# A change to a kernel

A Trainium2 kernel in raw Bass. Each change is traced through the code before it is run; then its result is given, and at the end why.

## The inputs

From the reference program:

~~~python
D_MODEL = 2048
BATCH = 1
SEQ = 256
DEPTH = 1
CHUNK = 64
Q_BLOCK = 128
ROPE_THETA = 10000.0
EPS = 1e-6
DA_HEADS = 8
DA_HEAD_DIM = 128
DA_V_DIM = 2 * DA_HEAD_DIM
DA_QK_WIDTH = DA_HEADS * 2 * DA_HEAD_DIM
DA_WIDTH = DA_HEADS * DA_V_DIM
RW_HEAD_DIM = 64
RW_HEADS = D_MODEL // RW_HEAD_DIM
RW_WIDTH = RW_HEADS * RW_HEAD_DIM
RW_DECAY_RANK = max(32, int(round(math.sqrt(D_MODEL) * 1.8 / 32)) * 32)
RW_AAA_RANK = max(32, int(round(math.sqrt(D_MODEL) * 1.8 / 32)) * 32)
RW_GATE_RANK = max(32, int(round(0.6 * D_MODEL ** 0.8 / 32)) * 32)
RW_GN_EPS = 1e-5 * RW_HEAD_DIM
RW_TOTAL = 3 * RW_WIDTH + RW_DECAY_RANK + RW_AAA_RANK + RW_GATE_RANK
D_FF = -(-8 * D_MODEL // (3 * 256)) * 256
OFF_DA_Q = 0
OFF_DA_K = OFF_DA_Q + DA_QK_WIDTH
OFF_DA_V = OFF_DA_K + DA_QK_WIDTH
OFF_RW = OFF_DA_V + DA_WIDTH
OFF_GATE = OFF_RW + RW_TOTAL
N_IN = OFF_GATE + 2 * D_MODEL
HEAD_DIM = 64
S5_CH = D_MODEL // 4
S5_GROUP = 16
S5_NG = S5_CH // S5_GROUP
S5_P = 64
NSA_KV = 4
def setup_inputs(seed=0):
    out = dict(first_inputs(seed))
    for name, value in second_inputs(seed + 1).items():
        if name != "x":
            out[name + "_2"] = value
    return out
def setup_inputs(seed=0):
    import zlib
    import numpy as np
    out = dict(_drawn_inputs(seed))
    spreads = {}
    factors = {'b_gate': 8.0,
     'rw_w_up': 4.356,
     'rw_k_k': 8.106,
     'rw_ln_b': 8.0,
     's5_lambda_re_2': 64.0,
     's5_lambda_im_2': 64.0,
     's5_log_dt_2': 64.0,
     's5_b_re_2': 64.0,
     's5_b_im_2': 64.0,
     's5_c_re_2': 64.0,
     's5_c_im_2': 64.0,
     's5_b_glu_2': 64.0,
     'nsa_cmp_pos_2': 35.389,
     'rel_bias_2': 6.234,
     'ffn_conv_b_2': 34.545,
     'ln_g_2': 8.275,
     'ln_b_2': 8.452}
    for name, (base, spread) in spreads.items():
        noise = np.random.default_rng([zlib.crc32(name.encode()), seed]).standard_normal(out[name].shape)
        drawn = base * np.exp(spread * noise) if base else spread * noise
        out[name] = __import__('jax').numpy.asarray(drawn.astype(out[name].dtype))
    for name, factor in factors.items():
        out[name] = (out[name] * factor).astype(out[name].dtype)
    return out
~~~

## The kernel

This version passes the check below. Parts that the changes do not touch are left out, as marked.

~~~python
import math
from contextlib import ExitStack
import numpy as np
import concourse.bass as bass
from concourse import mybir
F32 = mybir.dt.float32
ALU = mybir.AluOpType
ACT = mybir.ActivationFunctionType
AX = mybir.AxisListType
P = 128
D = 2048
T = 256
DB = D // P
D_FF = 5632
FB = D_FF // P
DA_HEADS = 8
# ... lines 17 to 19 left out
RW_HEADS = 32
RW_TILES = RW_HEADS // 2
C = 64
# ... lines 23 to 31 left out
RING = 4
SLOT = 16 * 256
# ... lines 34 to 47 left out
        self.name, self.units, self.slots, self.blocks, self.layout = name, units, slots, blocks, layout
        self.slot, self.bank, self.store = slot, bank, store
def plan():
    slot = bank = store = 0
    out = {}
    for name, units, slots, blocks, layout in STAGES:
# ... lines 54 to 58 left out
PLAN, N_SLOTS, N_STORED = plan()
# ... lines 60 to 100 left out
    half = 64
# ... lines 102 to 122 left out
NSA_CONST_W = _at
# ... lines 124 to 142 left out
def build(nc, t_in, t_out):
    ctx = ExitStack()
    with ctx:
        def sb(name, shape):
            return ctx.enter_context(nc.sbuf_tensor(name, shape, F32))
# ... lines 148 to 150 left out
        def sem(name):
            if name not in sems:
                sems[name] = ctx.enter_context(nc.semaphore(name))
            return sems[name]
        ring = sb("weight_ring", [P, RING, SLOT])
        xT = sb("xT", [P, DB, T])
        hT = sb("hT", [P, DB, T])
        yT = sb("yT", [P, DB, T])
        ostage = sb("out_stage", [P, RING, 512])
# ... lines 160 to 163 left out
        psg = [ctx.enter_context(nc.psum_tensor(f"product_bank{i}", [P, 512], F32)) for i in range(4)]
# ... lines 165 to 174 left out
        def carve(*widths, at=0):
            out = []
            for w in widths:
                out.append(arena[:, at:at + w])
                at += w
            assert at <= ARENA, at
            return out
        units = scratch("units", [N_STORED, P, 512])
# ... lines 183 to 188 left out
        w_ready = [sem(f"weight_slot{s}_ready") for s in range(RING)]
        w_used = sem("weight_slots_used")
        bank_free = [sem(f"product_bank{s}_free") for s in range(4)]
        stored = [sem(f"out_stage{s}_stored") for s in range(RING)]
        def stream_weights(sp):
            for s in range(RING):
                sp.dma_start(ring[:, s, :], weights[s, :, :]).then_inc(w_ready[s], 16)
            turns = N_SLOTS // RING
            with sp.Fori(1, turns) as i:
                for s in range(RING):
                    g = sp.snap(i * RING + s)
                    used = sp.snap(i * RING + (s - RING + 1))
                    sp.wait_ge(w_used, used)
                    sp.dma_start(ring[:, s, :], weights[bass.ds(g, 1), :, :].rearrange("o p n -> p (o n)"))\
                        .then_inc(w_ready[s], 16)
# ... lines 204 to 209 stand in the diff
                if st.units % 4 or st.units // 4 - first < 2 or st.slots < 1:
                    for u in range(st.units):
# ... lines 212 to 219 left out
        def wait(eng, s, value):
            if not isinstance(value, int) or value > 0:
                eng.wait_ge(s, value)
        def products(pe, name, src, ready=None, count=1):
            st = PLAN[name]
            if ready:
                pe.wait_ge(sem(ready), count)
            per_slot = max(1, int(1 / st.slots))
            slots = int(max(1, st.slots))
            def unit(i, j):
                b = (st.bank + j) % 4
                bank = psg[b]
                wait(pe, bank_free[b], i + (st.bank + j) // 4)
                for n in range(slots):
                    q = st.slot + (j // per_slot) * slots + n
                    s = q % RING
                    if j % per_slot == 0:
                        pe.wait_ge(w_ready[s], 16 * slots * i + 16 * (q // RING + 1))
                    cols = 256 * per_slot
                    w = ring[:, s, 0:st.blocks * cols].rearrange("p (k n) -> p k n", n=cols)
                    w = w[:, :, (j % per_slot) * 256:(j % per_slot) * 256 + 256]
                    for half in range(2):
                        for k in range(st.blocks):
                            kk = n * st.blocks + k
                            if st.layout == "T":
                                lhs, rhs = w[:, k, half * P:half * P + P], src[:, kk, :]
                            else:
                                lhs, rhs = src[:, kk, half * P:half * P + P], w[:, k, :]
                            out = bank[:, half * T:half * T + T]
                            first = kk == 0 and (slots == 1 or half == 0)
                            mm = pe.matmul(out, lhs, rhs, start=first, stop=kk == slots * st.blocks - 1,
                                           skip_group_check=slots > 1)
# ... lines 252 to 257 stand in the diff
        def store_units(act, name):
            st = PLAN[name]
            def unit(i, j):
                b, o = (st.bank + j) % 4, (st.store + j) % RING
                unit_done(act, st, i, j)
                wait(act, stored[o], 16 * i + 16 * ((st.store + j) // RING))
                act.activation(ostage[:, o, :], psg[b][:, :], ACT.Copy).then_inc(bank_free[b], 1)
                act.wait_ge(bank_free[b], i + (st.bank + j) // 4 + 1)
                row = i * 4 + (st.store + j)
# ... lines 267 to 272 stand in the diff
            for o in range(RING):
                wait(eng, stored[o], 16 * ((end - o + RING - 1) // RING))
# ... lines 275 to 292 left out
        def rms_act(act, tag, src, ready=None):
# ... lines 294 to 305 left out
        def rms_dve(dve, tag, src, gain, dst, add_to=None, done=None):
# ... lines 307 to 351 left out
        def into_y(act, name):
            st = PLAN[name]
            def unit(i, j):
                b = (st.bank + j) % 4
                unit_done(act, st, i, j)
                act.activation(yT[:, 2 * j:2 * j + 2, :], psg[b][:, :].rearrange("p (h t) -> p h t", h=2),
                               ACT.Copy).then_inc(bank_free[b], 1)
# ... lines 359 to 362 left out
        (rw["wl"], rw["al"], rw["gl"], rw["pack"], rw["p"], rw["x"], rw["sg"], rw["a"], rw["g"], rw["kk"],
         rw["sq"], rw["nrm"], rw["cum"], rw["cumex"], rw["Pex"], rw["Pin"], rw["Pinv"], rw["kka"], rw["Bt"],
         rw["kp"], rw["Kt"], rw["AR"], rw["rk"], rw["bonus"], rw["rows"], rw["GB"], rw["GK"], rw["d"]) = carve(
            256, 256, 512, 2 * RW_PW, 2 * 3 * 257, 768, 256, 256, 256, 256,
            256, 256, 256, 256, 256, 256, 256, 256, 256,
            256, 256, 512, 256, 256, 768, 512, 512, 256, at=4096)
# ... lines 369 to 374 stand in the diff
        def rw1_pool(pool):
# ... lines 376 to 378 left out
            pool.dma_start(arena[:, 4096:4096 + 512], units[lo, :, :]).then_inc(sem("lora_loaded"), 16)
            pool.dma_start(rw["gl"], units[lo + 1, :, :]).then_inc(sem("lora_loaded"), 16)
            for b in range(RW_TILES):
                s = b % 2
                if b >= 2:
                    pool.wait_ge(sem("rw1_tile_done"), b - 1)
# ... lines 385 to 394 left out
        def rw1_dve(dve):
# ... lines 396 to 398 left out
            for n, (buf, mu) in enumerate([(rw["wl"], "mu_wl"), (rw["al"], "mu_al"),
# ... lines 400 to 405 left out
                last = dve.scalar_tensor_tensor(buf, rw["d"], misc(mu), buf, ALU.mult, ALU.add)
            last.then_inc(sem("lora_mixed"), 1)
            dve.wait_ge(sem("rw_prev_zero"), 1)
            dve.wait_ge(sem("lora_ready"), 1)
            def tile(i, s):
# ... lines 411 to 417 stand in the diff
                    dve.tensor_tensor(t, rwx[:, s, c, 0:256], rwx[:, s, c, 1:257], ALU.subtract)
                dve.drain()
                for c, (x, mu) in enumerate([(xr, "mu_r"), (xk, "mu_k"), (xv, "mu_v")]):
                    t = [rw["d"], rw["kka"], rw["kp"]][c]
# ... lines 422 to 427 stand in the diff
                dve.drain()
# ... lines 429 to 434 left out
                dve.wait_ge(sem("rw1_norm"), b1)
# ... lines 436 to 442 left out
                dve.wait_ge(sem("rw1_powers"), b1)
# ... lines 444 to 447 left out
                dve.tensor_tensor(ar[:, :, 1, :], v3(xr), v3(rw["Pin"]), ALU.mult)
# ... lines 449 to 454 stand in the diff
                m = const("gram_mask").unsqueeze(1).to_broadcast([P, 2, 128])
                for head in range(2):
                    for kind, dst in enumerate([rw["GB"], rw["GK"]]):
                        two = lambda v: v.rearrange("p (u n) -> p u n", u=2)
# ... lines 459 to 469 stand in the diff
            act.activation(rw["gl"], rw["gl"], ACT.Sigmoid).then_inc(sem("lora_ready"), 1)
            def keep_tile(i, s):
                b1 = 2 * i + s + 1
                act.wait_ge(sem("rw1_tile_done"), b1)
                act.wait_ge(sem("rw1_rows"), b1)
                row = 2 * i + s
                dst = keep[row, :, :] if isinstance(i, int) else keep[bass.ds(row, 1), :, :].rearrange("o p n -> p (o n)")
                for name, src in [("AR", rw["AR"]), ("rows", rw["rows"]), ("GK", rw["GK"]),
                                  ("bonus", rw["bonus"]), ("g", rw["g"]), ("PC", PC_out)]:
                    a, z = KEEP_AT[name]
                    act.dma_start(dst[:, a:z], src).then_inc(sem("rw1_keeps"), 16)
                a, z = KEEP_AT["GBR"]
                gb = rw["GB"].rearrange("p (u w t) -> p u w t", u=4, w=2)
                act.dma_start(dst[:, a:z].rearrange("p (u t) -> p u t", u=4), gb[:, :, 1, :]).then_inc(sem("rw1_keeps"), 16)
                for par in range(2):
                    base = 8 * row if isinstance(i, int) else 8 * row
                    src = gb[64 * par:64 * par + 64, :, 0, :]
                    lu = l_units.rearrange("(b u par) (s t) -> b par s u t", u=4, par=2, s=C)
# ... lines 488 to 497 stand in the diff
                act.wait_ge(sem("rw1_lora_g"), b1)
# ... lines 499 to 521 stand in the diff
                b1 = 2 * i + s + 1
                pe.wait_ge(sem(f"rw1_in{s}"), 64 * i + 64)
                if not (isinstance(i, int) and i == 0 and s == 0):
                    pe.wait_ge(sem("rw1_rows"), b1 - 1)
                    pe.wait_ge(sem("rw1_tile_done"), b1 - 1)
                    pe.wait_ge(sem("rw1_bonus"), b1 - 1)
                pe.matmul(pm[3][:, 0:256], rwp[0:LORA, s, 0:P], rw["wl"][0:LORA, :], start=True, stop=True)
                pe.matmul(pm[3][:, 256:512], rwp[0:LORA, s, P:2 * P], rw["al"][0:LORA, :], start=True, stop=True)\
                    .then_inc(sem("rw1_lora_w"), 1)
# ... lines 531 to 536 stand in the diff
                pe.wait_ge(sem("rw1_norm"), b1)
# ... lines 538 to 543 stand in the diff
                        n = 2 * q + half
                        if n == 4:
                            pe.wait_ge(sem("rw1_bonus"), b1)
                        out = pm[3][:, n * P:n * P + P] if n < 4 else pm[0][:, (n - 4) * P:(n - 4) * P + P]
                        mm = pe.transpose(out, src[:, half * P:half * P + P], const("identity"))
                mm.then_inc(sem("rw1_turned"), 1)
                for kind, src in enumerate([rw["Bt"], rw["Kt"]]):
                    for c in range(NCH):
                        for head in range(2):
                            j = slice(64 * head, 64 * head + 64)
                            u = 2 * kind + c // 2
                            mm = pe.matmul(pm[1 + head][64 * (c % 2):64 * (c % 2) + 64, u * 128:u * 128 + 128],
# ... lines 556 to 572 stand in the diff
            dve.drain()
            dve.memset(inv_M[:, 0:C * C:C + 1], 1.0)
            dve.wait_ge(sem("inv_in"), 16)
            dve.drain()
            for t in range(1, C):
                tmp = inv_tmp[:, 0:t * t].rearrange("p (c s) -> p c s", c=t)
                dve.tensor_tensor(tmp, M[:, 0:t, 0:t],
                                  L[:, 0:t, t:t + 1].rearrange("p s o -> p o s").to_broadcast([P, t, t]), ALU.mult)
# ... lines 581 to 586 stand in the diff
            act.dma_start(m_units, inv_M).then_inc(sem("inv_stored"), 16)
        GT = 4
# ... lines 589 to 592 left out
        obT = yT
        def kept(name, g):
            a, z = KEEP_AT[name]
# ... lines 596 to 601 stand in the diff
                for g in range(GT):
                    b = GT * n + g
# ... lines 604 to 610 left out
        def rw2_pe(pe):
            def group(n):
                pe.wait_ge(sem("rw2_in"), rw2_steps(n))
                for c in range(NCH):
# ... lines 615 to 621 left out
                    def by_rows(terms):
                        seen = set()
                        for rows in (0, 1):
                            if rows:
                                pe.drain()
                            for r, quadrant, out, lhs, rhs in terms:
                                if r == rows:
                                    last = pe.matmul(out, lhs, rhs, start=quadrant not in seen, stop=True,
# ... lines 630 to 633 left out
                    for g, head in heads:
                        h, j, u = 2 * g + head, slice(64 * head, 64 * head + 64), 2 * head + c // 2
                        out = pm[0][tb, h * 64:h * 64 + 64]
# ... lines 637 to 648 stand in the diff
                        out = pm[3][j, g * 64:g * 64 + 64]
                        pe.matmul(out, row(0, g, head), r2_U[tb, h * 64:h * 64 + 64], start=True, stop=False)
                        mm = pe.matmul(out, row(1, g, head), row(2, g, head), start=False, stop=True)
                    mm.then_inc(sem("rw2_S_sum"), 1)
# ... lines 653 to 655 left out
                    for g, head in heads:
                        h, j, u = 2 * g + head, slice(64 * head, 64 * head + 64), 2 * head + c // 2
                        out = pm[2][j, g * 64:g * 64 + 64]
                        terms.append((head, head, out, r2_S[j, g * 64:g * 64 + 64],
                                      kept("AR", g)[j, c * 128 + 64:c * 128 + 128]))
# ... lines 661 to 675 stand in the diff
                    k = NCH * n + c
# ... lines 677 to 698 stand in the diff
                if n:
# ... lines 700 to 713 left out
                for pair in range(GT // 2):
# ... lines 715 to 725 left out
                    for h in range(2):
# ... lines 727 to 732 left out
                        dve.tensor_tensor(d, d, kept("bonus", g), ALU.add)
# ... lines 734 to 745 stand in the diff
        LAM = small[:, 20:22]
        def da_pool(pool):
            stage_stored(pool, "v")
            for h in range(DA_HEADS):
                s = h % 2
# ... lines 751 to 757 stand in the diff
            pe.wait_ge(sem("lam_in"), 1)
            pe.matmul(pm[0][:, 0:2], const("ones"), da_st[:, 0:2], start=True, stop=True).then_inc(sem("lam_sum"), 1)
            pe.wait_ge(sem("lam_done"), 1)
            def head(i, s):
                h1 = 2 * i + s + 1
                pe.wait_ge(sem(f"da_in{s}"), 48 * i + 48)
# ... lines 764 to 779 stand in the diff
                    pe.matmul(pm[3][:, e * T:e * T + T], v[:, 0, e * P:e * P + P], da_pt[:, 0:256], start=True, stop=False)
# ... lines 781 to 794 stand in the diff
            dve.tensor_tensor(LAM[:, 0:1], da_st[:, 3:4], da_st[:, 2:3], ALU.subtract)
# ... lines 796 to 799 left out
            def head(i, s):
# ... lines 801 to 810 left out
# ... lines 811 to 816 stand in the diff
# ... lines 817 to 832 left out
                for qb, (a, z) in enumerate([(0, 256), (256, 384)]):
# ... lines 834 to 839 stand in the diff
                for e in range(2):
                    o = oaT[:, 2 * h + e, :] if isinstance(h, int) else \
                        arena[:, bass.ds(h * 512 + e * 256, 256)]
# ... lines 843 to 856 stand in the diff
                    for m in range(2):
                        n = 2 * qb + m
# ... lines 859 to 909 stand in the diff
            st = PLAN["ffn_in"]
            def unit(i, j):
# ... lines 912 to 916 left out
                act.activation(silu[:, j % 4, :], psg[b][:, 0:T], ACT.Silu).then_inc(sem("ffn_silu"), 1)
# ... lines 918 to 980 left out
        def s5_dve(dve):
# ... lines 982 to 1058 left out
            for i in range(ST):
# ... lines 1060 to 1081 left out
                S = s5_t[:, 3072 + 512 * (i % 2):3072 + 512 * (i % 2) + 512]
# ... lines 1083 to 1100 left out
        def s5_pe(pe):
# ... lines 1102 to 1110 left out
            for i in range(ST):
# ... lines 1112 to 1117 left out
                S = s5_t[:, 3072 + 512 * (i % 2):3072 + 512 * (i % 2) + 512]
# ... lines 1119 to 1164 left out
                pe.wait_ge(sem("attn_head_done"), SB_AT + h + 1)
# ... lines 1166 to 1177 left out
                act.activation(hT[r, 4 + b, :], pm[2][r, 0:256], ACT.Copy).then_inc(sem("attn_head_done"), 1)
# ... lines 1179 to 1193 left out
        NH, NG, NCMP = 16, 4, 15
        (n_q, n_kd, n_v, n_kcs, n_bias, n_BC, n_g, n_oc) = carve(2048, 2048, 1024, 2 * 1028, 768, 480, 96, NSA_CONST_W)
        at = 2048 + 2048 + 1024 + 2056 + 768 + 480 + 96 + NSA_CONST_W
# ... lines 1197 to 1210 left out
            pool.wait_ge(sem("attn_head_done"), SB_AT + SB_HEADS)
# ... lines 1212 to 1234 left out
                    pool.wait_ge(sem("attn_head_done"), NSA_AT_HEAD + h - 1)
# ... lines 1236 to 1298 left out
                pe.wait_ge(sem("attn_head_done"), NSA_AT_HEAD + h + 1)
# ... lines 1300 to 1332 left out
                act.activation(hT[r, 8 + b, :], pm[0][r, 0:256], ACT.Copy).then_inc(sem("attn_head_done"), 1)
# ... lines 1334 to 1409 left out
                pe.wait_ge(sem("attn_head_done"), XA_AT + h + 1)
# ... lines 1411 to 1421 left out
                act.activation(xoT[:, h, :], pm[2][:, 0:T], ACT.Copy).then_inc(sem("attn_head_done"), 1)
# ... lines 1423 to 1461 left out
        def conv_dve(dve):
# ... lines 1463 to 1466 left out
            def unit(i, j):
# ... lines 1468 to 1472 left out
                U, V = cvu[:, j % 4, :, :], cvt[:, j % 2, :, :]
# ... lines 1474 to 1479 left out
                for h in range(2):
                    last = dve.scalar_tensor_tensor(V[:, h, :], U[:, h, 0:256], col(h, 0), V[:, h, :], ALU.mult, ALU.add)
                dve.drain().then_inc(sem("conv_done"), 1)
                dve.nop().then_inc(sem("conv_read"), 1)
# ... lines 1484 to 1489 left out
            with dve.Fori(1, st.units // 4) as i:
                for j in range(4):
# ... lines 1492 to 1497 stand in the diff
        @block.gpsimd
        def _(pool):
# ... lines 1500 to 1507 stand in the diff
            sb_pool(pool)
# ... lines 1509 to 1515 left out
        def _(pe):
            pe.wait_ge(sem("consts_loaded"), 16)
# ... lines 1518 to 1531 stand in the diff
            products(pe, "ffn_in", hT, ready="ffn_in")
            products(pe, "ffn_out", fT, ready="ffn_ready")
# ... lines 1534 to 1553 left out
        def _(act):
# ... lines 1555 to 1566 stand in the diff
            rms_act(act, "ffn_pre", xT[:, :, :], ready="x_mixed")
# ... lines 1568 to 1585 left out
# ... lines 1586 to 1595 stand in the diff
            ffn_dve(dve)
            rms_dve(dve, "ffn_post", yT[:, :, :], "g_ffn_post", yT[:, :, :], add_to=xT[:, :, :], done="block1_done")
# ... lines 1598 to 1605 left out
def slots_of(w, blocks, cols=256):
    rows, n = w.shape
    parts = rows // (P * blocks)
# ... lines 1609 to 1620 left out
    parts = {n: slots_of(w[:, a:b], 16) for n, (a, b) in cols.items()}
# ... lines 1622 to 1667 left out
    lora, gate_cols = w_in[:, 12288:12736], w_in[:, 12736:16832]
    lora = np.concatenate([padded(lora[:, 0:96], P), padded(lora[:, 96:192], P), lora[:, 192:448]], 1)
    interleave = lambda w: np.stack([w[:, :D_FF].reshape(D, FB, P), w[:, D_FF:].reshape(D, FB, P)], 2).reshape(D, 2 * D_FF)
    parts = {
        "rkv": slots_of(rwkv, 16), "lora": slots_of(lora, 16),
        "qk": slots_of(np.concatenate([da_q, da_k], 1), 16), "v": slots_of(da_v, 16),
        "gates": slots_of(gate_cols, 16), "branch_a": slots_of(i["w_branch_a"][0], 16),
        "branch_b": slots_of(i["w_branch_b"][0], 16), "out": slots_of(i["w_out"][0], 16),
        "ffn_in": slots_of(interleave(i["w_ffn_in"][0]), 16), "ffn_out": slots_of(i["w_ffn_out"][0], 11),
# ... lines 1677 to 1731 left out
~~~

## The check

Each version is built for the chip and then run in the instruction-level simulator with its race detector on. The run must end, and the outputs must be finite and agree with the reference within bounds. A version can fail by a data race, a semaphore race, a deadlock, NaN or inf, wrong values, a read of memory that it has not written, or a refusal by the build. The simulator fills memory that was never written with NaN and refuses most reads of bytes that still belong to an earlier tile.

## Change 1, to the kernel above

~~~diff
--- before.py
+++ after.py
@@ -204,6 +204,17 @@
             for g in range(turns * RING, N_SLOTS):
                 sp.wait_ge(w_used, g - RING + 1)
                 sp.dma_start(ring[:, g % RING, :], weights[g, :, :]).then_inc(w_ready[g % RING], 16)
+        def run(steps):
+            for _ in steps:
+                pass
+        def weave(products_, mixer, every):
+            for n, _ in enumerate(mixer):
+                for _ in range(every(n) if callable(every) else every):
+                    next(products_, None)
+            run(products_)
+        def chain(*parts):
+            for part in parts:
+                yield from part
         def groups(eng, st):
             def over(body):
                 first = 1 if (st.bank < 4 or st.slot < RING) else 0
@@ -252,6 +263,26 @@
                     if j % per_slot == per_slot - 1:
                         mm.then_inc(w_used, 1)
             groups(pe, st)(unit)
+        def quarters(pe, name, src, ready=None, count=1):
+            st = PLAN[name]
+            if ready:
+                pe.wait_ge(sem(ready), count)
+            for u in range(st.units):
+                b, s = (st.bank + u) % 4, (st.slot + u) % RING
+                wait(pe, bank_free[b], (st.bank + u) // 4)
+                pe.wait_ge(w_ready[s], 16 * ((st.slot + u) // RING + 1))
+                w = ring[:, s, :].rearrange("p (k n) -> p k n", n=256)
+                for half in range(2):
+                    for k in range(16):
+                        if st.layout == "T":
+                            lhs, rhs = w[:, k, half * P:half * P + P], src[:, k, :]
+                        else:
+                            lhs, rhs = src[:, k, half * P:half * P + P], w[:, k, :]
+                        mm = pe.matmul(psg[b][:, half * T:half * T + T], lhs, rhs, start=k == 0, stop=k == 15)
+                        if k == 7 or (k == 15 and half == 0):
+                            yield
+                mm.then_inc(w_used, 1)
+                yield
         def unit_done(eng, st, i, j):
             slots, per_slot = int(max(1, st.slots)), max(1, int(1 / st.slots))
             eng.wait_ge(w_used, i * 4 * slots + st.slot + (j // per_slot + 1) * slots)
@@ -267,6 +298,19 @@
                 act.dma_start(units[bass.ds(row, 1), :, :].rearrange("o p n -> p (o n)") if not isinstance(row, int)
                               else units[row, :, :], ostage[:, o, :]).then_inc(stored[o], 16)
             groups(act, st)(unit)
+        def store_quarters(act, name):
+            st = PLAN[name]
+            for u in range(st.units):
+                yield
+                yield
+                yield
+                b, o = (st.bank + u) % 4, (st.store + u) % RING
+                unit_done(act, st, 0, u)
+                wait(act, stored[o], 16 * ((st.store + u) // RING))
+                act.activation(ostage[:, o, :], psg[b][:, :], ACT.Copy).then_inc(bank_free[b], 1)
+                act.wait_ge(bank_free[b], (st.bank + u) // 4 + 1)
+                act.dma_start(units[st.store + u, :, :], ostage[:, o, :]).then_inc(stored[o], 16)
+                yield
         def stage_stored(eng, name):
             st = PLAN[name]
             end = st.store + st.units
@@ -369,6 +413,7 @@
         rwp = rw["pack"].rearrange("p (s n) -> p s n", s=2)
         rwx = rw["p"].rearrange("p (s c n) -> p s c n", s=2, c=3)
         PC_out = small[:, 8:12]
+        KEPT = 16 * 9
         def rwkv_unit(u):
             st = PLAN["rkv"]
             return units[st.store + u, :, :]
@@ -411,7 +456,7 @@
                 b1 = 2 * i + s + 1
                 dve.wait_ge(sem(f"rw1_in{s}"), 64 * i + 64)
                 if not (isinstance(i, int) and i == 0 and s == 0):
-                    dve.wait_ge(sem("rw1_kept"), b1 - 1)
+                    dve.wait_ge(sem("rw1_keeps"), KEPT * (b1 - 1))
                 dx = rw["GB"]
                 for c, (x, mu) in enumerate([(xr, "mu_r"), (xk, "mu_k"), (xv, "mu_v")]):
                     t = [rw["d"], rw["kka"], rw["kp"]][c]
@@ -422,6 +467,7 @@
                     last = dve.scalar_tensor_tensor(x, t, pcol(s, mu), rwx[:, s, c, 1:257], ALU.mult, ALU.add)
                 dve.drain()
                 dve.tensor_scalar(rw["kk"], xk, pcol(s, "k_k"), None, ALU.mult).then_inc(sem("rw1_kk_raw"), 1)
+                yield
                 dve.wait_ge(sem("rw1_sigmoids"), b1)
                 dve.tensor_scalar(rw["sg"], rw["sg"], -math.exp(-0.5), None, ALU.mult)
                 dve.tensor_scalar(rw["kp"], rw["a"], -1.0, pcol(s, "k_a"), ALU.add, ALU.mult)
@@ -449,6 +495,7 @@
                 dve.tensor_tensor(rw["Bt"], rw["kka"], rw["Pinv"], ALU.mult)
                 dve.tensor_tensor(rw["Kt"], rw["kp"], rw["Pinv"], ALU.mult)
                 dve.tensor_copy(PC_out, rw["Pin"][:, C - 1:T:C]).then_inc(sem("rw1_operands"), 1)
+                yield
                 dve.wait_ge(sem("rw1_bonus_sum"), b1)
                 dve.tensor_tensor(rw["bonus"], pm[0][:, 256:512], xv, ALU.mult).then_inc(sem("rw1_bonus"), 1)
                 dve.wait_ge(sem("rw1_grams"), b1)
@@ -459,11 +506,9 @@
                         last = dve.tensor_tensor(two(dst[:, 256 * head:256 * head + 256]),
                                                  two(pm[1 + head][:, 256 * kind:256 * kind + 256]), m, ALU.mult)
                 last.then_inc(sem("rw1_tile_done"), 1)
-            tile(0, 0)
-            tile(0, 1)
-            with dve.Fori(1, RW_TILES // 2) as i:
-                tile(i, 0)
-                tile(i, 1)
+                yield
+            for b in range(RW_TILES):
+                yield from tile(b // 2, b % 2)
         def rw1_act(act):
             act.wait_ge(sem("lora_mixed"), 1)
             act.activation(rw["wl"], rw["wl"], ACT.Tanh)
@@ -488,10 +533,10 @@
                     d = lu[row, par, :, :, :] if isinstance(i, int) else \
                         lu[bass.ds(row, 1), par, :, :, :].rearrange("o s u t -> s (o u) t")
                     act.dma_start(d, src).then_inc(sem("rw1_keeps"), 16)
-                act.wait_ge(sem("rw1_keeps"), 16 * 9 * b1)
-                act.nop().then_inc(sem("rw1_kept"), 1)
             def tile(i, s):
                 b1 = 2 * i + s + 1
+                if b1 > 1:
+                    act.wait_ge(sem("rw1_keeps"), KEPT * (b1 - 1))
                 act.wait_ge(sem("rw1_lora_w"), b1)
                 act.activation(rw["sg"], pm[3][:, 0:256], ACT.Sigmoid, bias=pcol(s, "w0"))
                 act.activation(rw["a"], pm[3][:, 256:512], ACT.Sigmoid, bias=pcol(s, "a0"))
@@ -499,23 +544,23 @@
                 act.activation(rw["g"], pm[1][:, 0:256], ACT.Copy).then_inc(sem("rw1_sigmoids"), 1)
                 act.wait_ge(sem("rw1_kk_raw"), b1)
                 act.activation(rw["sq"], rw["kk"], ACT.Square).then_inc(sem("rw1_kk_sq"), 1)
+                yield
                 act.wait_ge(sem("rw1_kk_sum"), b1)
                 act.activation(rw["nrm"], pm[0][:, 0:256], ACT.Sqrt).then_inc(sem("rw1_norm"), 1)
                 act.wait_ge(sem("rw1_cum"), b1)
                 act.activation(rw["Pex"], rw["cumex"], ACT.Exp)
                 act.activation(rw["Pin"], rw["cum"], ACT.Exp)
                 act.activation(rw["Pinv"], rw["cum"], ACT.Exp, scale=-1.0).then_inc(sem("rw1_powers"), 1)
+                yield
                 act.wait_ge(sem("rw1_turned"), b1)
                 r = rw["rows"].rearrange("p (q n) -> p q n", q=6)
                 act.activation(r[:, 0:4, :], pm[3][:, 0:512].rearrange("p (q n) -> p q n", q=4), ACT.Copy)
                 act.activation(r[:, 4:6, :], pm[0][:, 0:256].rearrange("p (q n) -> p q n", q=2), ACT.Copy)\
                     .then_inc(sem("rw1_rows"), 1)
                 keep_tile(i, s)
-            tile(0, 0)
-            tile(0, 1)
-            with act.Fori(1, RW_TILES // 2) as i:
-                tile(i, 0)
-                tile(i, 1)
+                yield
+            for b in range(RW_TILES):
+                yield from tile(b // 2, b % 2)
         def rw1_pe(pe):
             pe.wait_ge(sem("lora_ready"), 1)
             def tile(i, s):
@@ -531,6 +576,7 @@
                 pe.matmul(pm[1][:, 0:256], rwp[:, s, 2 * P:3 * P], rw["gl"][:, 0:256], start=True, stop=False)
                 pe.matmul(pm[1][:, 0:256], rwp[:, s, 3 * P:4 * P], rw["gl"][:, 256:512], start=False, stop=True)\
                     .then_inc(sem("rw1_lora_g"), 1)
+                yield
                 pe.wait_ge(sem("rw1_kk_sq"), b1)
                 pe.matmul(pm[0][:, 0:256], const("head_ones"), rw["sq"], start=True, stop=True)\
                     .then_inc(sem("rw1_kk_sum"), 1)
@@ -538,6 +584,7 @@
                 pe.wait_ge(sem("rw1_cum"), b1)
                 pe.matmul(pm[0][:, 256:512], const("head_ones"), rw["rk"], start=True, stop=True)\
                     .then_inc(sem("rw1_bonus_sum"), 1)
+                yield
                 pe.wait_ge(sem("rw1_operands"), b1)
                 for q, src in enumerate([rw["Bt"], rw["Kt"], xv]):
                     for half in range(2):
@@ -556,17 +603,16 @@
                                            src[j, c * C:c * C + C], rw["AR"][j, c * 128:c * 128 + 128],
                                            start=True, stop=True)
                 mm.then_inc(sem("rw1_grams"), 1)
-            tile(0, 0)
-            tile(0, 1)
-            with pe.Fori(1, RW_TILES // 2) as i:
-                tile(i, 0)
-                tile(i, 1)
-        inv_L, inv_M, inv_tmp = carve(C * C, C * C, C * C, at=4096)
+                yield
+            for b in range(RW_TILES):
+                yield from tile(b // 2, b % 2)
+        inv_L, inv_M = carve(C * C, C * C, at=4096)
+        inv_tmp = yT[:, :, :].rearrange("p b t -> p (b t)")
         def inv_pool(pool):
-            pool.wait_ge(sem("rw1_kept"), RW_TILES)
+            pool.wait_ge(sem("rw1_keeps"), KEPT * RW_TILES)
             pool.dma_start(inv_L, l_units).then_inc(sem("inv_in"), 16)
         def inv_dve(dve):
-            dve.wait_ge(sem("rw1_kept"), RW_TILES)
+            dve.wait_ge(sem("rw1_keeps"), KEPT * RW_TILES)
             L = inv_L.rearrange("p (s t) -> p s t", s=C)
             M = inv_M.rearrange("p (c t) -> p c t", c=C)
             dve.memset(inv_M, 0.0)
@@ -581,6 +627,7 @@
                 dve.drain()
                 last = dve.reduce_sum(M[:, 0:t, t:t + 1], tmp, AX.X)
                 dve.drain()
+                yield
             dve.nop().then_inc(sem("inv_done"), 1)
         def inv_act(act):
             act.wait_ge(sem("inv_done"), 1)
@@ -596,6 +643,7 @@
             return r2k[:, g, a:z]
         def rw2_pool(pool):
             pool.wait_ge(sem("inv_stored"), 16)
+            pool.wait_ge(sem("attn_head_done"), DA_HEADS)
             for n in range(RW_TILES // GT):
                 if n:
                     pool.wait_ge(sem("rw2_group_done"), n)
@@ -637,12 +685,14 @@
                         terms.append((head, par, out, kept("AR", g)[j, c * 128:c * 128 + 64], r2_S[j, g * 64:g * 64 + 64]))
                         terms.append((par, par, out, kept("GK", g)[tb, u * 128:u * 128 + 64], row(2, g, head)))
                     by_rows(terms).then_inc(sem("rw2_X_sum"), 1)
+                    yield
                     pe.wait_ge(sem("rw2_X"), k + 1)
                     for g, head in heads:
                         h, u = 2 * g + head, 2 * head + c // 2
                         mm = pe.matmul(pm[1][tb, h * 64:h * 64 + 64], r2m[tb, g, u, :],
                                        r2_X[tb, h * 64:h * 64 + 64], start=True, stop=True)
                     mm.then_inc(sem("rw2_U_sum"), 1)
+                    yield
                     pe.wait_ge(sem("rw2_U"), k + 1)
                     for g, head in heads:
                         h, j = 2 * g + head, slice(64 * head, 64 * head + 64)
@@ -661,15 +711,18 @@
                         terms.append((par, head, out, r2_U[tb, h * 64:h * 64 + 64], kept("GBR", g)[tb, u * 64:u * 64 + 64]))
                         terms.append((par, head, out, row(2, g, head), kept("GK", g)[tb, u * 128 + 64:u * 128 + 128]))
                     by_rows(terms).then_inc(sem("rw2_Y_sum"), 1)
+                    yield
                 for pair in range(GT // 2):
                     q = (GT // 2) * n + pair
                     pe.wait_ge(sem("rw2_Y"), NCH * (n + 1))
                     pe.matmul(pm[0][:, :], const("head_mean"), r2_Y[:, pair * 512:pair * 512 + 512], start=True, stop=True)\
                         .then_inc(sem("rw2_mean"), 1)
+                    yield
                     pe.wait_ge(sem("rw2_sq"), q + 1)
                     pe.matmul(pm[1][:, :], const("head_mean"), r2_sq, start=True, stop=True).then_inc(sem("rw2_var"), 1)
+                    yield
             for n in range(RW_TILES // GT):
-                group(n)
+                yield from group(n)
         def rw2_act(act):
             def group(n):
                 for c in range(NCH):
@@ -677,22 +730,27 @@
                     tb = slice(64 * (c % 2), 64 * (c % 2) + 64)
                     act.wait_ge(sem("rw2_X_sum"), k + 1)
                     act.activation(r2_X[tb, :], pm[0][tb, :], ACT.Copy).then_inc(sem("rw2_X"), 1)
+                    yield
                     act.wait_ge(sem("rw2_U_sum"), k + 1)
                     act.activation(r2_U[tb, :], pm[1][tb, :], ACT.Copy).then_inc(sem("rw2_U"), 1)
+                    yield
                     act.wait_ge(sem("rw2_Y_sum"), k + 1)
                     if n and c == 0:
                         act.wait_ge(sem("rw2_group_done"), n)
                     act.activation(r2_Y.rearrange("p (g t) -> p g t", g=GT)[:, :, c * C:c * C + C],
                                    pm[2][:, 0:256].rearrange("p (g t) -> p g t", g=GT), ACT.Copy)\
                         .then_inc(sem("rw2_Y"), 1)
+                    yield
                 for pair in range(GT // 2):
                     q = (GT // 2) * n + pair
                     act.wait_ge(sem("rw2_centred"), q + 1)
                     act.activation(r2_sq, r2_d, ACT.Square).then_inc(sem("rw2_sq"), 1)
+                    yield
                     act.wait_ge(sem("rw2_var"), q + 1)
                     act.activation(r2_sq, pm[1][:, :], ACT.Sqrt, bias=small[:, 2:3]).then_inc(sem("rw2_root"), 1)
+                    yield
             for n in range(RW_TILES // GT):
-                group(n)
+                yield from group(n)
         def rw2_dve(dve):
             def group(n):
                 dve.wait_ge(sem("rw2_in"), rw2_steps(n))
@@ -734,12 +792,13 @@
                         dve.drain()
                         last = dve.tensor_tensor(obT[:, b, :], d, kept("g", g), ALU.mult)
                 last.then_inc(sem("rw2_group_done"), 1)
+                yield
             for n in range(RW_TILES // GT):
-                group(n)
+                yield from group(n)
         SB_AT, NSA_AT_HEAD, XA_AT = DA_HEADS, DA_HEADS + 8, DA_HEADS + 8 + 16
         NSA_SOFT_AT, XA_SOFT_AT = DA_HEADS, DA_HEADS + 16
         oaT = arena[:, 0:4096].rearrange("p (b t) -> p b t", b=DB)
-        DA_AT = 4096
+        DA_AT = 12288
         (da_in, da_q, da_k, da_t, da_s, da_p, da_pt, da_sq, da_r, da_st) = carve(
             2 * 1536, 512, 512, 512, 768, 384, 384, 512, 256, 16, at=DA_AT)
         dain = da_in.rearrange("p (s c n) -> p s c n", s=2, c=3)
@@ -751,7 +810,7 @@
                 if h >= 2:
                     pool.wait_ge(sem("attn_head_done"), h - 1)
                 elif h == 0:
-                    pool.wait_ge(sem("rw2_group_done"), RW_TILES // GT)
+                    pool.wait_ge(sem("rw1_keeps"), KEPT * RW_TILES)
                 for c, row in enumerate([PLAN["qk"].store + h, PLAN["qk"].store + 8 + h, PLAN["v"].store + h]):
                     pool.dma_start(dain[:, s, c, :], units[row, :, :]).then_inc(sem(f"da_in{s}"), 16)
         def da_pe(pe):
@@ -764,16 +823,19 @@
                 pe.matmul(pm[0][:, :], const("rotate"), dain[:, s, 0, :], start=True, stop=True)
                 pe.matmul(pm[1][:, :], const("rotate"), dain[:, s, 1, :], start=True, stop=True)\
                     .then_inc(sem("da_rotated"), 1)
+                yield
                 pe.wait_ge(sem("da_roped"), h1)
                 for m in range(2):
                     q, k = da_q[:, m * T:m * T + T], da_k[:, m * T:m * T + T]
                     pe.matmul(pm[m][:, 0:256], q[:, P:T], k, start=True, stop=True)
                     mm = pe.matmul(pm[m][:, 256:384], q[:, 0:P], k[:, 0:P], start=True, stop=True)
                 mm.then_inc(sem("attn_scores"), 1)
+                yield
                 pe.wait_ge(sem("attn_probs"), h1)
                 pe.transpose(pm[2][:, 0:128], da_p[:, 256:384], const("identity"))
                 pe.transpose(pm[2][:, 128:256], da_p[:, 0:128], const("identity"))
                 pe.transpose(pm[2][:, 256:384], da_p[:, 128:256], const("identity")).then_inc(sem("attn_turned"), 1)
+                yield
                 pe.wait_ge(sem("attn_pt"), h1)
                 for e in range(2):
                     v = dain[:, s, 2, :].rearrange("p (h e) -> p h e", h=2)
@@ -781,14 +843,15 @@
                     mm = pe.matmul(pm[3][:, e * T + P:e * T + T], v[:, 1, e * P:e * P + P], da_pt[:, 256:384],
                                    start=False, stop=True)
                 mm.then_inc(sem("attn_out"), 1)
+                yield
                 pe.wait_ge(sem("da_sq"), h1)
                 pe.matmul(pm[2][:, 0:256], const("ones"), da_sq[:, 0:256], start=True, stop=False)
                 pe.matmul(pm[2][:, 0:256], const("ones"), da_sq[:, 256:512], start=False, stop=True)\
                     .then_inc(sem("da_sq_sum"), 1)
+                yield
                 pe.wait_ge(sem("attn_head_done"), h1)
-            with pe.Fori(0, DA_HEADS // 2) as i:
-                head(i, 0)
-                head(i, 1)
+            for h in range(DA_HEADS):
+                yield from head(h // 2, h % 2)
         def da_dve(dve):
             dve.tensor_tensor(da_st[:, 0:2], misc("lam_q"), misc("lam_k"), ALU.mult).then_inc(sem("lam_in"), 1)
             dve.wait_ge(sem("lam_exp"), 1)
@@ -811,6 +874,7 @@
                 dve.drain()
                 dve.tensor_tensor(da_q, da_q, da_t, ALU.add)
                 dve.tensor_tensor(da_k, da_k, da_sq, ALU.add).then_inc(sem("da_roped"), 1)
+                yield
                 dve.wait_ge(sem("attn_scores"), h1)
                 S = da_s.rearrange("p (m n) -> p m n", m=2)
                 for m in range(2):
@@ -834,6 +898,9 @@
                     last = dve.scalar_tensor_tensor(da_p[:, a:z], S[:, 1, a:z], da_st[:, 12 + qb:13 + qb], da_t[:, a:z],
                                                     ALU.mult, ALU.add)
                 last.then_inc(sem("attn_probs"), 1)
+                yield
+                yield
+                yield
                 dve.wait_ge(sem("da_root"), h1)
                 dve.reciprocal(da_r, da_r)
                 dve.drain()
@@ -843,14 +910,15 @@
                     last = dve.scalar_tensor_tensor(o, pm[3][:, e * T:e * T + T], da_st[:, 14 + e:15 + e], da_r,
                                                     ALU.mult, ALU.mult)
                 last.then_inc(sem("attn_head_done"), 1)
-            with dve.Fori(0, DA_HEADS // 2) as i:
-                head(i, 0)
-                head(i, 1)
+                yield
+            for h in range(DA_HEADS):
+                yield from head(h // 2, h % 2)
         def da_act(act):
             act.wait_ge(sem("lam_sum"), 1)
             act.activation(da_st[:, 2:4], pm[0][:, 0:2], ACT.Exp).then_inc(sem("lam_exp"), 1)
             def head(i, s):
                 h1 = 2 * i + s + 1
+                yield
                 act.wait_ge(sem("attn_max"), h1)
                 S = da_s.rearrange("p (m n) -> p m n", m=2)
                 for qb, (a, z) in enumerate([(0, 256), (256, 384)]):
@@ -859,51 +927,67 @@
                         act.activation(S[:, m, a:z], S[:, m, a:z], ACT.Exp, scale=float(P) ** -0.5,
                                        bias=da_st[:, 4 + n:5 + n], accum_out=da_st[:, 8 + n:9 + n])
                 act.drain().then_inc(sem("attn_exp"), 1)
+                yield
                 act.wait_ge(sem("attn_turned"), h1)
                 act.activation(da_pt, pm[2][:, 0:384], ACT.Copy).then_inc(sem("attn_pt"), 1)
+                yield
                 act.wait_ge(sem("attn_out"), h1)
                 act.activation(da_sq, pm[3][:, :], ACT.Square).then_inc(sem("da_sq"), 1)
+                yield
                 act.wait_ge(sem("da_sq_sum"), h1)
                 act.activation(da_r, pm[2][:, 0:256], ACT.Sqrt, scale=1.0 / 256, bias=small[:, 1:2])\
                     .then_inc(sem("da_root"), 1)
-            with act.Fori(0, DA_HEADS // 2) as i:
-                head(i, 0)
-                head(i, 1)
+                yield
+            for h in range(DA_HEADS):
+                yield from head(h // 2, h % 2)
         gates = arena[:, 4096:4096 + 8192].rearrange("p (b t) -> p b t", b=32)
-        mixT = hT
+        mixT = hT[:, :, :]
         def gates_pool(pool):
             stage_stored(pool, "gates")
-            pool.wait_ge(sem("attn_head_done"), DA_HEADS)
+            pool.wait_ge(sem("rw2_group_done"), RW_TILES // GT)
             st = PLAN["gates"]
             for n in range(16):
                 pool.dma_start(gates[:, 2 * n:2 * n + 2, :].rearrange("p b t -> p (b t)"), units[st.store + n, :, :])\
-                    .then_inc(sem("gates_in"), 16)
+                    .then_inc(sem(f"gates_in{n // 8}"), 16)
+        def branch_a_act(act):
+            st = PLAN["branch_a"]
+            act.wait_ge(w_used, PLAN["gates"].slot + 16)
+            for u in range(8):
+                yield
+                yield
+                yield
+                b = (st.bank + u) % 4
+                unit_done(act, st, 0, u)
+                act.activation(mixT[:, 2 * u:2 * u + 2, :], psg[b][:, :].rearrange("p (h t) -> p h t", h=2), ACT.Copy)\
+                    .then_inc(bank_free[b], 1)
+                yield
+            act.drain().then_inc(sem("branch_a_ready"), 1)
         def gates_dve(dve):
-            dve.wait_ge(sem("gates_in"), 256)
             b = params[:, 16 * NORMS.index("b_gate_a"):16 * NORMS.index("b_gate_a") + 32]
-            dve.tensor_tensor(gates, gates, b.unsqueeze(2).to_broadcast([P, 32, T]), ALU.add)\
-                .then_inc(sem("gates_biased"), 1)
+            for w in range(2):
+                g = gates[:, 16 * w:16 * w + 16, :]
+                dve.wait_ge(sem(f"gates_in{w}"), 128)
+                dve.tensor_tensor(g, g, b[:, 16 * w:16 * w + 16].unsqueeze(2).to_broadcast([P, 16, T]), ALU.add)\
+                    .then_inc(sem("gates_biased"), 1)
             dve.wait_ge(sem("gates_open"), 1)
-            dve.wait_ge(w_used, PLAN["gates"].slot + 16)
-            for name in ("branch_a", "branch_b"):
-                st = PLAN[name]
-                for u in range(8):
-                    b = (st.bank + u) % 4
-                    unit_done(dve, st, 0, u)
-                    mix = mixT[:, 2 * u:2 * u + 2, :]
-                    ps = psg[b][:, :].rearrange("p (h t) -> p h t", h=2)
-                    if name == "branch_a":
-                        last = dve.tensor_tensor(mix, ps, gates[:, 2 * u:2 * u + 2, :], ALU.mult)
-                        last.then_inc(bank_free[b], 1)
-                    else:
-                        g = gates[:, 16 + 2 * u:16 + 2 * u + 2, :]
-                        dve.tensor_tensor(g, ps, g, ALU.mult).then_inc(bank_free[b], 1)
-                        dve.drain()
-                        last = dve.tensor_tensor(mix, mix, g, ALU.add)
+            dve.wait_ge(sem("branch_a_ready"), 1)
+            dve.tensor_tensor(mixT, mixT, gates[:, 0:16, :], ALU.mult)
+            dve.wait_ge(sem("gates_open"), 2)
+            st = PLAN["branch_b"]
+            for u in range(8):
+                b = (st.bank + u) % 4
+                unit_done(dve, st, 0, u)
+                mix = mixT[:, 2 * u:2 * u + 2, :]
+                g = gates[:, 16 + 2 * u:16 + 2 * u + 2, :]
+                dve.tensor_tensor(g, psg[b][:, :].rearrange("p (h t) -> p h t", h=2), g, ALU.mult).then_inc(bank_free[b], 1)
+                dve.drain()
+                dve.tensor_tensor(mix, mix, g, ALU.add)
             dve.drain().then_inc(sem("mix_ready"), 1)
         def gates_act(act):
-            act.wait_ge(sem("gates_biased"), 1)
-            act.activation(gates, gates, ACT.Sigmoid).then_inc(sem("gates_open"), 1)
+            for w in range(2):
+                g = gates[:, 16 * w:16 * w + 16, :]
+                act.wait_ge(sem("gates_biased"), w + 1)
+                act.activation(g, g, ACT.Sigmoid).then_inc(sem("gates_open"), 1)
         fT = arena[:, 0:FB * T].rearrange("p (b t) -> p b t", b=FB)
         silu = carve(4 * T, at=16384)[0].rearrange("p (s t) -> p s t", s=4)
         def ffn_act(act):
@@ -1492,6 +1576,13 @@
                     unit(i, j)
             dve.drain().then_inc(sem("conv_ready"), 1)
         block = ctx.enter_context(nc.Block())
+        def beside_da(n):
+            return 1 + (n % 5 in (1, 3, 4))
+        def beside_rw2(n):
+            return n % 2
+        def inverse_steps(n):
+            share = lambda m: round((C - 1) * (m / (5 * DA_HEADS)) ** (1 / 3))
+            return share(n + 1) - share(n)
         @block.sync
         def _(sp):
             stream_weights(sp)
@@ -1500,8 +1591,8 @@
             load_inputs(pool)
             rw1_pool(pool)
             inv_pool(pool)
+            da_pool(pool)
             rw2_pool(pool)
-            da_pool(pool)
             gates_pool(pool)
             mem_pool(pool)
             s5_pool(pool)
@@ -1518,14 +1609,10 @@
             rms_pe(pe, "mix_pre")
             products(pe, "rkv", hT, ready="mix_in")
             products(pe, "lora", hT)
-            products(pe, "qk", hT)
-            products(pe, "v", hT)
-            products(pe, "gates", hT)
-            rw1_pe(pe)
-            rw2_pe(pe)
-            da_pe(pe)
-            products(pe, "branch_a", oaT, ready="gates_open")
-            products(pe, "branch_b", obT)
+            weave(chain(quarters(pe, "qk", hT), quarters(pe, "v", hT)), rw1_pe(pe), 2)
+            weave(quarters(pe, "gates", hT), da_pe(pe), beside_da)
+            weave(quarters(pe, "branch_a", oaT, ready="attn_head_done", count=DA_HEADS), rw2_pe(pe), beside_rw2)
+            products(pe, "branch_b", obT, ready="rw2_group_done", count=RW_TILES // GT)
             products(pe, "out", mixT, ready="mix_ready")
             rms_pe(pe, "mix_post")
             rms_pe(pe, "ffn_pre")
@@ -1555,12 +1642,12 @@
             act.wait_ge(sem("small_set"), 1)
             act.wait_ge(sem("x_loaded"), 16)
             rms_act(act, "mix_pre", xT[:, :, :])
-            for name in ("rkv", "lora", "qk", "v", "gates"):
-                store_units(act, name)
-            rw1_act(act)
+            store_units(act, "rkv")
+            store_units(act, "lora")
+            weave(chain(store_quarters(act, "qk"), store_quarters(act, "v")), rw1_act(act), 2)
+            weave(store_quarters(act, "gates"), da_act(act), beside_da)
             inv_act(act)
-            rw2_act(act)
-            da_act(act)
+            weave(branch_a_act(act), rw2_act(act), beside_rw2)
             gates_act(act)
             into_y(act, "out")
             rms_act(act, "mix_post", yT[:, :, :])
@@ -1586,10 +1673,9 @@
         def _(dve):
             dve.wait_ge(sem("params_loaded"), 16)
             rms_dve(dve, "mix_pre", xT[:, :, :], "g_mix_pre", hT[:, :, :], done="mix_in")
-            rw1_dve(dve)
-            inv_dve(dve)
-            rw2_dve(dve)
-            da_dve(dve)
+            run(rw1_dve(dve))
+            weave(inv_dve(dve), da_dve(dve), inverse_steps)
+            run(rw2_dve(dve))
             gates_dve(dve)
             rms_dve(dve, "mix_post", yT[:, :, :], "g_mix_post", yT[:, :, :], add_to=xT[:, :, :], done="x_mixed")
             rms_dve(dve, "ffn_pre", xT[:, :, :], "g_ffn_pre", hT[:, :, :], done="ffn_in")
~~~

### Trace

1. Hunks in order.
- Helpers `run`, `weave`, `chain`: generators only.
- `quarters` (PE): banks `psg`, `w_ready`, `w_used`, `bank_free`, four yields per unit.
- `store_quarters` (ACT): `ostage`, `units`, `stored`, `bank_free`.
- `KEPT = 144`; the DVE wait changes from `rw1_kept` to `rw1_keeps`.
- rw1 DVE/ACT/PE: Fori becomes 16 unrolled tiles with three yields each. The end-of-tile ACT wait and nop go, and a start-of-tile ACT wait comes.
- Inverse: `inv_tmp` moves to `yT`; the waits move to `rw1_keeps`; a yield per column.
- rw2: pool waits `attn_head_done` 8; yields in PE, ACT and DVE.
- DA: `DA_AT` 12288; pool waits `rw1_keeps` instead of `rw2_group_done`; heads unrolled.
- Gates: pool waits `rw2_group_done`; `gates_in` split in two; branch_a is evacuated by ACT into `mixT` = `hT`.
- Block bodies: rw1 beside qk/v, DA beside gates and the inverse, rw2 beside branch_a. DA now precedes rw2.

2. Weave counts. qk+v have 24 units, so 96 quarters. rw1_pe yields 3 per tile, 48 in all, times 2 = 96. `da_pe` yields 5 per head, 40. `beside_da` gives 8 per five steps, so 64 = 16 units times 4. rw2 yields per group 4*3+2*2 = 16, 64 in all, and `n % 2` gives 32 = 8 units times 4. ACT mirrors these: rw1 3, DA 5 (`yield` first, then exp, pt, sq, root), rw2 16. `da_dve` also yields 5 per head, and the `inverse_steps` shares sum to 63. The counts close.

3. Could the ring protocol deadlock? A PE unit finishes at its fourth quarter with `mm.then_inc(w_used, 1)`, and ACT's store of unit u comes at the same fourth index, behind the same mixer step. For unit u+4 PE waits on `bank_free`, 16 quarters later. ACT at that index has only needed PE work of equal or earlier index. This closes.

4. `rw1_keeps`: nine DMAs per tile (6 + GBR + 2), each +16, = 144. Tile 1 (b1=2) waits 144 on ACT and DVE; the last tile waits 144*15 = 2160; pool and the inverse wait 2304. Could a next tile's keeps fill the DVE count early? ACT issues tile b1's keeps only after `rw1_tile_done` b1, which DVE sends after its own wait for 144*(b1-1). Each count is the full total issued so far, so it means all data has landed. Without the old end-of-tile wait, does ACT overwrite `sg`, `a` or `g` under a DMA? The new `act.wait_ge(sem("rw1_keeps"), KEPT * (b1 - 1))` stands ahead of those writes. Closed.

5. Arena ranges. `inv_L`, `inv_M` take 4096..12288. DA takes 12288 + 3072 + 1536 + 768 + 768 + 512 + 256 + 16 = 19216. They are disjoint. `ARENA` is left out, so its bound cannot be checked. DA's input region overlaps the rw1 buffers' tail, but pool waits 2304 of `rw1_keeps` first. `da_st` starts at 19200; the visible rw widths give 4096 + 10246 + 2*RW_PW, and `RW_PW` is left out. `inv_tmp` needs 63*63 = 3969 columns and `yT` has 16*256 = 4096. `obT` is written later by the same DVE, after `inv_done` work. Where the r2 buffers sit is in left-out lines, so their distance from `oaT` is not judged.

6. PSUM banks at the seam rw1 → DA. The old order put rw2 between them; rw2 waits for `rw2_in`, behind `inv_stored` and all keeps. Now PE, after tile 15, runs two quarters and enters `da_pe`, whose first lines are:
`pe.wait_ge(sem("lam_in"), 1)`
`pe.matmul(pm[0][:, 0:2], const("ones"), da_st[:, 0:2], ...)`.
Question: has ACT finished with `pm[0]`? ACT's last read in tile 15 is
`act.activation(r[:, 4:6, :], pm[0][:, 0:256]...)` with `.then_inc(sem("rw1_rows"), 1)`, bringing `rw1_rows` to 16.
Inside rw1_pe the guard is `pe.wait_ge(sem("rw1_rows"), b1 - 1)`, at most 15. No tile 16 follows to wait for 16.

7. Could `lam_in` carry the order? DVE sends it at the start of `da_dve`, reached right after `run(rw1_dve(dve))`. `weave` takes its mixer first, so `inv_dve`'s wait for 2304 keeps comes later than `lam_in`. DVE's printed waits in tile 15 are `rw1_in1`, keeps 2160, sigmoids 16, norm 16, powers 16, bonus_sum 16 and grams 16. ACT increments powers before it waits for `rw1_turned`. Grams comes from PE, which issues them after the `rw1_turned` increment without waiting for ACT. Nothing in this chain is behind ACT's row copy.

8. Could the two quarters between carry it? With n = 47 they are indices 94 and 95, the last half of unit 23. Unit 23 began at index 92, with a `bank_free` wait for unit 19. ACT evacuated unit 19 at index 79, mixer step 39, in tile 13. `w_ready` comes from the sync queue, which waits only on `w_used`, a PE count. No edge from ACT's tile 15 row copy exists. The later `da_in0` wait does include the keeps, and hence the rows, but it stands after the lambda matmul. `lam_done` and `lam_exp` are also later.

9. So the PE write to `pm[0][:, 0:2]` and the ACT read of `pm[0][:, 0:256]` are unordered, on the same bytes. The Trainium skill's PSUM page says that two engines on one bank and quadrant at once raise a collision, and that the guard must be by semaphore. ACT usually finishes while DVE masks the grams, but that is timing, not an order.

10. Remaining places. DA head 0's `pm` writes follow `da_in0`, hence all keeps and all rows. branch_a: ACT writes `hT` only after `w_used` reaches `PLAN["gates"].slot + 16`, so the gates products have read it. `gates_pool` waits for `rw2_group_done` 4, after rw2's readers. branch_b waits for the same count for `obT`. `gates_in0` and `gates_in1` each reach 8*16 = 128. The DVE multiply of `mixT` and the later `mix` add on unit 0 have the `g` multiply and a drain between them. These close.

11. Weighing. Only the seam between `rw1_rows` 16 and the lambda matmul is open, and the missing edge exists on every schedule, so a detector that follows orderings should report it. No deadlock or value fault was found ahead of it. Unseen are `ARENA`, `RW_PW` and the r2 placement. The forecast is a data race on PSUM bank `pm[0]`.

Verdict before the run: it fails with a data race (chance of passing: 17 in 100).

### Result

The version failed with a data race.

~~~text
PsumBankConflict: PSUM bank conflict (core 0): PE WRITE(mixer_bank0) and the earlier Activation READ(mixer_bank0) both use PSUM bank 4, partitions 0-31, and nothing orders them: the earlier instruction is Activation instruction #397 and engine PE is only synchronized with Activation instructions through #395.
Prior Instruction I-8429 : ACT Activation out=[dt.float32@arena_set+13850:[[19328, 128], [1, 256]]] in=[dt.float32@mixer_bank0_set:[[512, 128], [1, 256]], 0, 1, 0] func=ActivationFunctionType.Copy  update:S[rw1_rows]++1
Current Instruction I-2230 :  PE Matmult wait:S[lam_in]>=1 out=[dt.float32@mixer_bank0_set:[[512, 128], [1, 2]]] in=[dt.float32@arena_set+19200:[[19328, 128], [1, 2]], dt.float32@consts_set+128:[[2560, 128], [1, 128]]] start_tensor_calc=True stop_tensor_calc=True tile_size=(128, 128) tile_position=(0, 0)  update:S[lam_sum]++1
~~~

## Trying a fix

Step 6 found this fault: PE's I-2230 is the lambda matmul into `pm[0]` (bank 4), and ACT's I-8429, instruction #397, is tile 15's row copy, which raises `rw1_rows` to 16. PE is ordered only through #395; the repair must wait for 16.

~~~diff
--- before.py
+++ after.py
@@ -815,4 +815,5 @@
                     pool.dma_start(dain[:, s, c, :], units[row, :, :]).then_inc(sem(f"da_in{s}"), 16)
         def da_pe(pe):
+            pe.wait_ge(sem("rw1_rows"), RW_TILES)
             pe.wait_ge(sem("lam_in"), 1)
             pe.matmul(pm[0][:, 0:2], const("ones"), da_st[:, 0:2], start=True, stop=True).then_inc(sem("lam_sum"), 1)
~~~

`RW_TILES` is 16, the count raised by the last row copy, so the lambda matmul follows ACT's last read of `pm[0]`. No cycle arises: that copy needs only `rw1_turned`, which PE raised earlier. Head 0 is already behind `da_in0`, and rw2 behind `attn_head_done` 8. The remaining risk is a later fault that this race hid, likely in the left-out placement of the r2 buffers; the printed seams appear closed. Chance of passing: 80 in 100.

The patched version passed the check.

The run confirms that the wait on `rw1_rows` closes the reported pair; no further fault shows in the check, and the patched version was not run on a chip. The patch cures the fault and keeps every weave, giving up just the unordered overlap of the lambda matmul with the last row copies. The forecast's "ACT's last read of `pm[0]`" holds for rw1 alone: `da_act` reads `pm[0][:, 0:2]` afterwards.

## Why change 1 failed

The rule comes from the Trainium skill's PSUM page: two engines that use one bank and quadrant need a semaphore between them. Before the change `rw2_pe` followed rw1, and its wait on `rw2_in` stood behind a pool chain that included all keeps and hence the last row copies. On a chip an overlap raises `PSUM_COLLISION` and can corrupt the read, so harm is possible there, depending on timing.

The trace in hindsight. The verdict was right, and by the true pair. Step 6 decided it, and steps 7 and 8 ruled out the other possible orders, through `lam_in` and `bank_free`. The weave counts (96, 64, 32), 144 per tile, the 2304 total and the end 19216 recount correctly.

Step 5 left `ARENA` and `RW_PW` open. The message gives an arena pitch of 19328, so 19216 fits. Its +13850 puts `rows` at 13338 and the end of the rw1 buffers at 15386, below `da_st` at 19200, so `RW_PW` is 522. The placement of the r2 buffers rested on left-out lines; the patched version's pass leaves no reported fault there.

To carry over. When phases are reordered and per-tile guards wait for `b1 - 1`, check that the next phase's first access to each PSUM bank is ordered after every other engine's last access to the same bank and quadrant, including for any setup matmul that precedes the phase's input wait.
